# A change to a kernel

A Trainium2 kernel in raw Bass. Each change is traced through the code before it is run; then its result is given, and at the end why.

## The inputs

From the reference program:

~~~python
D_MODEL = 1024
BATCH = 1
SEQ = 256
DEPTH = 1
DEC_BATCH = 8
DEC_SEQ = 1
PAST_LEN = 2048
PAGE_SIZE = 128
N_BRANCH = 4
BR_WIDTH = D_MODEL // 2
N_GROUPS = 4
GROUP_CH = BR_WIDTH // N_GROUPS
CHUNK = 128
CONV_B_WIDTH = 3
POOL_WINDOWS = (2, 4, 8, 16)
POOL_STATE = max(POOL_WINDOWS) - 1
CONF_WIDTH = 31
N_EXPERTS = 64
TOP_K = 8
N_EXPERT_GROUPS = 8
TOPK_GROUPS = 4
D_EXPERT = D_MODEL // 4
D_SHARED = D_EXPERT
ROUTED_SCALE = 2.5
EPS = 1e-6
A_COLS = 2 * BR_WIDTH
B_COLS = 3 * BR_WIDTH
C_COLS = BR_WIDTH
D_COLS = 2 * BR_WIDTH
G_COLS = N_BRANCH * D_MODEL
IN_COLS = A_COLS + B_COLS + C_COLS + D_COLS + G_COLS
IN_SPLITS = (A_COLS, A_COLS + B_COLS, A_COLS + B_COLS + C_COLS, A_COLS + B_COLS + C_COLS + D_COLS)
kernel_name = "hybrid_gated_conv_pool_chunkmlp_moe_decoder_step"
~~~

The reference program's inputs, by name, type and shape:

~~~text
x_prompt: float32 [1, 256, 1024]
x_sample: float32 [8, 1, 1024]
state_conv: float32 [1, 8, 2, 512]
state_pool: float32 [1, 8, 15, 512]
state_conf: float32 [1, 8, 30, 512]
c_prompt: float32 [1, 1024]
c_sample: float32 [8, 1024]
ada_w: float32 [1, 1024, 6144]
ada_b: float32 [1, 6144]
norm1_g: float32 [1, 1024]
norm2_g: float32 [1, 1024]
w_in: float32 [1, 1024, 8192]
sgu_ln_g: float32 [1, 512]
sgu_ln_b: float32 [1, 512]
sgu_w: float32 [1, 4, 128, 128]
sgu_b: float32 [1, 4, 128]
conv_w: float32 [1, 3, 512]
pool_w: float32 [1, 4, 128, 128]
pool_scale: float32 [1, 512]
conf_w: float32 [1, 31, 512]
conf_b: float32 [1, 512]
conf_ln_g: float32 [1, 512]
conf_ln_b: float32 [1, 512]
w_branch: float32 [1, 4, 512, 1024]
w_out: float32 [1, 1024, 1024]
router_w: float32 [1, 1024, 64]
router_bias: float32 [1, 64]
e_gate: float32 [1, 64, 1024, 256]
e_up: float32 [1, 64, 1024, 256]
e_down: float32 [1, 64, 256, 1024]
s_gate: float32 [1, 1024, 256]
s_up: float32 [1, 1024, 256]
s_down: float32 [1, 256, 1024]
final_g: float32 [1024]
~~~

## The kernel

This version passes the check below. Parts that the changes do not touch are left out, as marked.

~~~python
from contextlib import ExitStack
import numpy as np
import concourse.bass as bass
from concourse import mybir
F32 = mybir.dt.float32
F32R = mybir.dt.float32r
I32 = mybir.dt.int32
BF16 = mybir.dt.bfloat16
ALU = mybir.AluOpType
ACT = mybir.ActivationFunctionType
AX = mybir.AxisListType
P = 128
D = 1024
# ... lines 14 to 17 left out
NS = 8
TOK = SEQ + NS
TILES = [(0, P), (P, P), (2 * P, NS)]
NC_ROWS = NS + 1
HC, HP, HF = 2, 15, 30
NE = 64
NG = 8
TOPG = 4
FE = D // 4
EPS = 1e-6
ROUTED_SCALE = 2.5
BLK = 512
UNIT = BLK // 2
ADA_TILE = 32
ADA_COLS = BLK // 4
# ... lines 33 to 42 left out
FIRST_BRANCH = SPLIT_AT["win", 8 + 2 * BR_ORDER[0], 0]
PER_BRANCH = 6
# ... lines 45 to 48 left out
FINAL_ORDER = (2, 0, 1)
X2_AT = {t: MIX_JOBS.index((t, 1)) + 1 for t in MIX_ORDER}
LIST_BANK = 7
# ... lines 52 to 103 left out
CAP = P
ROUNDS = -(-TOK // CAP)
UNROLL = 4
NPARAM = 8
HALF = CAP // 2
QUARTER = CAP // 4
FIXED = 4
GROUPS = NE // UNROLL - 1
ROWS_OF_JOB = (CAP, QUARTER, HALF, QUARTER)
# ... lines 113 to 118 stand in the diff
def bass_decoder_step(nc, x_prompt, x_sample, state_conv, state_pool, state_conf, c_prompt, c_sample,
                      ada_w, ada_b, norm1_g, norm2_g, w_in, sgu_ln_g, sgu_ln_b, sgu_w, sgu_b,
                      conv_w, pool_w, pool_scale, conf_w, conf_b, conf_ln_g, conf_ln_b,
# ... lines 122 to 125 left out
    with ExitStack() as ctx:
        def sb(name, shape, dt=F32):
            return ctx.enter_context(nc.sbuf_tensor(name, shape, dt))
        twins = {}
        def sb_twin(name, shape):
            t = sb(name, shape)
            at = nc.sbuf_base - 4 * int(np.prod(shape[1:]))
# ... lines 133 to 138 left out
        psum = ctx.enter_context(nc.psum_tensor("psum", [P, NBANK, 512], F32))
        wexp = sb_twin("wexp", [P, UNROLL, SLOTF])
# ... lines 141 to 144 left out
        def take(n):
            at = used[0]
# ... lines 147 to 161 left out
        x_sb = sb("x_sb", [P, 3, D])
        xn = sb_twin("xn", [P, 3, D])
        hT = sb_twin("hT", [P, KT, TOK])
        mod_room = sb("mod_room", [P, 4 * D])
        mod = mod_room[0:NC_ROWS, :]
        bc = sb("bc", [P, 4, D])
# ... lines 168 to 187 left out
        ident = sb("ident", [P, P])
# ... lines 189 to 220 left out
        cnt_f = sb("cnt_f", [P, 2])
        cnt_i = sb("cnt_i", [P, 1], I32)
        tokid_i = sb("tokid_i", [P, 3], I32)
# ... lines 224 to 229 stand in the diff
        wsr = bc[:, 0, 0:BR].rearrange("p (g q) -> p g q", g=CT)
        st_rows = bc[:, 3, :].rearrange("p (a c) -> p a c", a=2)
        st_conf, st_conv, st_pool = st_rows[:, 0, :], st_rows[:, 1, :], bc[:, 1, 0:BR]
        y_rows = mT[:, :, :].rearrange("p k t -> p (k t)")[:, 0:2 * D].rearrange("p (b d) -> p b d", b=2)
        xg = [xn[:, 0, :], xn[:, 1, :], xn[:, 2, :], bc[:, 2, :]]
        used[0] = 0
        def in_mid(n):
            at = CT * TOK + used[0]
            used[0] += n
            assert at + n <= 4 * D
            return mid[:, at:at + n]
        slot_gate = in_mid(6 * NE).rearrange("p (t a e) -> p t a e", t=3, a=2)
        slot_gate_T = in_mid(3 * P).rearrange("p (t c) -> p t c", t=3)
# ... lines 243 to 248 stand in the diff
        order_large_i = posm[:, 0:2, :].rearrange("p t e -> p (t e)").bitcast(I32)
        order_half_i, order_quarter_i = posm[:, 2, :].bitcast(I32), sel[:, 2, :].bitcast(I32)
        expert_i = sel[:, 0:2, :].rearrange("p a e -> p (a e)").bitcast(I32)
# ... lines 252 to 258 left out
        v_cols = sg[:, 0:CT, :]
        squares = early[:, AT_CGP:AT_CGP + D]
        spare_hi = [early[:, AT_GLUP:AT_GLUP + KT * UNIT], early[:, AT_YBR1:AT_YBR1 + KT * UNIT]]
# ... lines 262 to 272 stand in the diff
        bank_free = [sem(f"bank_free{b}") for b in range(NBANK)]
# ... lines 274 to 280 stand in the diff
                   x_norm h_split v_ready ws_ready ld_param pooled_ready g2_rows dconv_ready sq_ready
                   y_split m_split sel_ready h_raw oh_ready list_done shared_taken act_ready
                    tact_done x_oh x_list x_xgt x_gu x_act x_tact x_actT
# ... lines 284 to 286 left out
        S = {n: sem(n) for n in names}
        fin_ld = [sem(f"fin_ld{t}") for t in range(3)]
# ... lines 289 to 293 left out
        def await_full(eng, name):
            b, before = bank_of(name)
            eng.wait_ge(bank_full[b], before + 1)
            return psum[:, b, :]
        def free(ins, name):
            return ins.then_inc(bank_free[bank_of(name)[0]], 1)
        def await_freed(eng, name):
            b, before = bank_of(name)
            eng.wait_ge(bank_free[b], before + 1)
        def rows_of(i, t, n, a, b):
            return mod[0:n, i * D + a:i * D + b] if t == 2 else bc[0:n, i, a:b]
        def need(eng, sem_, value):
            if not isinstance(value, int) or value > 0:
                eng.wait_ge(sem_, value)
        def unit_source(kind, j, h):
# ... lines 309 to 311 left out
            at = j * BLK + h * UNIT
# ... lines 313 to 328 left out
        def await_unit(eng, u):
            i = SPLIT_AT[u]
            eng.wait_ge(ring_full[i % RING], 16 * (i // RING + 1))
        w_gu = [wexp[:, s, 0:4096].rearrange("p (a k f) -> p k a f", a=2, k=KT) for s in range(UNROLL)]
        w_dn = [wexp[:, s, 4096:6144].rearrange("p (j n) -> p j n", j=2) for s in range(UNROLL)]
        def rows_used(i, j):
            return CAP if isinstance(i, int) and i == 0 else ROWS_OF_JOB[j]
        def shared_piece_at(i, j):
            m = UNROLL * (i - SHARED_FROM) + j if isinstance(i, int) else -1
            return m if 0 <= m < 6 else None
        def slots_of(i, j):
            return max(rows_used(i, j), HALF)
# ... lines 341 to 356 stand in the diff
            sp.dma_start(crow[0:NS], c_sample).then_inc(S["ld_c"], 16)
            sp.dma_start(crow[NS:NC_ROWS], c_prompt).then_inc(S["ld_c"], 16)
            def load(dst, src, name):
# ... lines 360 to 363 left out
            def load_parameters():
                await_full(sp, ("modT", 3))
# ... lines 366 to 382 left out
            for i, u in enumerate(SPLIT):
                if i < RING:
                    await_full(sp, ("ada", i // 2))
                else:
                    await_full(sp, last_job(SPLIT[i - RING], 1))
# ... lines 388 to 390 left out
                n, at = divmod(i - FIRST_BRANCH, PER_BRANCH)
                if i >= FIRST_BRANCH:
# ... lines 393 to 397 left out
                    if 0 < n < 4 and at == 2:
                        await_full(sp, ("ada", 3 + 2 * n))
                        load_ada(4 + 2 * n)
                    if n < 4 and at == 5:
                        await_full(sp, ("ada", 4 + 2 * n))
                        load_ada(5 + 2 * n)
            await_full(sp, ("ada", 11))
# ... lines 405 to 411 stand in the diff
            sp.wait_ge(S["h2_ready"], 1)
            sp.dma_start(sh_dn, s_down[0].rearrange("(p j) n -> p j n", j=2)).then_inc(S["sh_down_load"], 16)
            def rows_of_expert(view, e):
                return view[e] if isinstance(e, int) else view[bass.ds(e, 1)].rearrange("e p n -> (e p) n")
            def expert_of(i, j):
                if isinstance(i, int) and i == 0:
                    return j
                at = UNROLL * i + j
                entry = order_i[0:1, at:at + 1] if isinstance(i, int) else order_i[0:1, bass.ds(at, 1)]
                return sp.value_load(entry, min_val=0, max_val=NE - 1)
            def load_gate_up(e, s):
                sp.dma_start(wexp[:, s, 0:2048], rows_of_expert(gate_v, e)).then_inc(gu_full[s], 16)
                sp.dma_start(wexp[:, s, 2048:4096], rows_of_expert(up_v, e)).then_inc(gu_full[s], 16)
            def load_down(e, s):
                sp.dma_start(wexp[:, s, 4096:6144], rows_of_expert(down_v, e)).then_inc(down_full[s], 16)
            sp.wait_ge(S["h2_stored"], 3 * 16)
# ... lines 428 to 436 left out
            def reload(i, s):
                n = UNROLL * i + s
                e = expert_of(i, s)
                sp.wait_ge(S["up_done"], n - 3)
# ... lines 441 to 445 left out
                sp.wait_ge(S["down_done"], 2 * (n - 4))
# ... lines 447 to 454 left out
            sp.wait_ge(S["down_done"], 2 * (NE - 4))
            load_down(final, UNROLL - 1)
            def extra(r, job, n):
                sp.wait_ge(S["x_xt"], n + 1)
# ... lines 459 to 471 stand in the diff
                dst = y_sample[:, 0, :] if t == 2 else y_prompt[0, t0:t0 + n, :]
                sp.dma_start(dst, x_sb[0:n, t, :]).then_inc(S["out_done"], 16)
            sp.wait_ge(S["out_done"], 3 * 16)
        @block.gpsimd
        def _(pool):
            n_chain = [0]
            def link(ins):
                n_chain[0] += 1
                ins.then_inc(S["pool_chain"], 1)
                pool.wait_ge(S["pool_chain"], n_chain[0])
            g = nc.gpsimd
            link(g.memset(ident[:], 0.0))
            g.affine_select(out=ident[:], in_=ident[:], compare_op=ALU.not_equal, fill=1.0, base=0,
                            pattern=[[-1, P]], channel_multiplier=1).then_inc(S["consts"], 1)
# ... lines 486 to 492 left out
            g.affine_select(out=lower[:], in_=lower[:], compare_op=ALU.is_ge, fill=0.0, base=-1,
                            pattern=[[1, P]], channel_multiplier=-1)
            g.affine_select(out=trig[:], in_=trig[:], compare_op=ALU.is_ge, fill=0.0, base=-1,
                            pattern=[[1, NG], [-1, NG]], channel_multiplier=0)
            g.affine_select(out=valid[:], in_=valid[:], compare_op=ALU.is_ge, fill=0.0, base=TOK - 1,
                            pattern=[[-P, 3]], channel_multiplier=-1)
            g.iota(iota_i, pattern=[[1, 16]], base=0, channel_multiplier=0)
            g.iota(order_large_i.rearrange("p (a b m l) -> p a b m l", a=2, b=2, m=8), pattern=[[8, 2], [64, 2], [1, 8], [16, 4]],
                   base=0, channel_multiplier=0)
# ... lines 502 to 519 left out
            g.affine_select(out=wsr, in_=wsr, compare_op=ALU.is_ge, fill=0.0, base=0,
                            pattern=[[0, CT], [-1, P]], channel_multiplier=1).then_inc(S["wg_masked"], 1)
# ... lines 522 to 525 left out
            def spread(i):
# ... lines 527 to 533 left out
                g.dma_start(h_table[i:i + 1], mod[NS:NC_ROWS, i * D:(i + 1) * D]).then_inc(S["row_out"], 16)
                pool.wait_ge(S["row_out"], 16 * (i + 1))
                need(pool, S["rows_spread"], 16 * i)
                g.dma_start(bc[:, i, :], h_table[i:i + 1, :].to_broadcast([P, D])).then_inc(S["rows_spread"], 16)
            for i in range(4):
                spread(i)
            pool.wait_ge(S["rows_spread"], 4 * 16)
            for m, t in enumerate(MIX_ORDER):
                t0, n = TILES[t]
# ... lines 543 to 549 stand in the diff
                e = UNROLL * i + j
                pool.wait_ge(S["lst_ready"], e + 1)
                need(pool, S["xt_done"], e - 3)
                pool.sem_inc(S["dma_may_go"], 1)
# ... lines 554 to 557 left out
            def scatter(i, j):
                e = UNROLL * i + j
                pool.wait_ge(S["scatter_row_ready"], e + 1)
                need(pool, S["scattered"], 16 * e)
                pool.wait_ge(S["ys_act"], e + 1)
                pool.wait_ge(S["ys_dve"], e + 1)
                pool.sem_inc(S["dma_may_go"], 1)
                n = rows_used(i, j)
                g.indirect_dma_start(out=y_even, out_offset=bass.IndirectOffsetOnAxis(ap=scatter_row[0:n, j, :].bitcast(mybir.dt.uint32), axis=0),
                                     in_=y_rows[0:n, j % 2, :], in_offset=None,
                                     bounds_check=last_token, oob_is_err=False, compute_op=ALU.add).then_inc(S["scattered"], 16)
            await_full(pool, ("h2T", MIX_ORDER[-1], 1))
            for j in range(UNROLL):
# ... lines 571 to 579 stand in the diff
            body(0, first=True)
            body(1)
            for i in range(2, SHARED_FROM + 2):
                body(i)
# ... lines 584 to 592 stand in the diff
                g.indirect_dma_start(out=xg[0], out_offset=None, in_=h_table,
                                     in_offset=bass.IndirectOffsetOnAxis(ap=idx[:, 0, 0:1].bitcast(mybir.dt.uint32), axis=0),
# ... lines 595 to 607 stand in the diff
        @block.tensor
        def _(pe):
            mm = nc.tensor.matmul
# ... lines 611 to 725 left out
            for n, k in enumerate(BR_ORDER):
# ... lines 727 to 743 left out
                for d in range(KT):
# ... lines 745 to 748 left out
                    at = d % 2 * P
# ... lines 750 to 753 left out
            def turn_h(t):
                t0, n = TILES[t]
# ... lines 756 to 761 left out
            for t, j in MIX_JOBS:
                t0, n = TILES[t]
# ... lines 764 to 776 left out
            def logits(out, t, ks):
                t0, n = TILES[t]
# ... lines 779 to 837 left out
            def shared_down(m):
                t, h = divmod(m, 2)
                t0, n = TILES[t]
# ... lines 841 to 875 left out
            def turn_act(i, j):
                e = UNROLL * i + j
                pe.wait_ge(S["act_ready"], e + 1)
                need(pe, S["actT_ready"], e)
                if rows_used(i, j) == QUARTER:
                    turn(psum[:, 2, 0:P], act[:, j % 2, 0:P], P).then_inc(S["tact_done"], 1)
                    return
                for h in range(2):
                    last = turn(psum[:, 2, h * P:(h + 1) * P], act[:, j % 2, h:FE:2], P)
                last.then_inc(S["tact_done"], 1)
            def down(i, j):
                e = UNROLL * i + j
                a, w = actT[:, j % 2], w_dn[j]
                pe.wait_ge(S["actT_ready"], e + 1)
                pe.wait_ge(down_full[j], 16 * (i + 1))
                need(pe, S["ys_act"], e)
                if rows_used(i, j) == QUARTER:
                    need(pe, S["ys_dve"], e)
                    for f in range(2):
                        for q in range(4):
                            last = mm(psum[q * QUARTER:(q + 1) * QUARTER, 3 + q // 2, 0:FE], a[:, f, 0:QUARTER], w[:, f, q * FE:(q + 1) * FE],
                                      start=(f == 0), stop=(f == 1), tile_position=(0, q * QUARTER))
                            if f and q % 2:
                                last.then_inc(S["down_done"], 1)
                elif rows_used(i, j) == CAP:
                    for h in range(2):
                        if h:
                            need(pe, S["ys_dve"], e)
                        for f in range(2):
                            last = mm(psum[:, 3 + h, :], a[:, f, :], w[:, f, h * BLK:(h + 1) * BLK], start=(f == 0), stop=(f == 1))
                        last.then_inc(S["down_done"], 1)
                else:
                    need(pe, S["ys_dve"], e)
                    for f in range(2):
                        left = mm(psum[HALF:CAP, 3, :], a[:, f, 0:HALF], w[:, f, 0:BLK], start=(f == 0), stop=(f == 1), tile_position=(0, HALF))
                        if f:
                            left.then_inc(S["down_done"], 1)
                        right = mm(psum[0:HALF, 4, :], a[:, f, 0:HALF], w[:, f, BLK:], start=(f == 0), stop=(f == 1), tile_position=(0, 0))
                    right.then_inc(S["down_done"], 1)
# ... lines 915 to 919 left out
            def sort():
                pe.wait_ge(S["sort_back"], 1)
                pe.wait_ge(S["sort_rank"], 1)
# ... lines 923 to 928 stand in the diff
                    pi, pj = (i if j else i - 1), (j - 1) % UNROLL
                    up(i, j, (0, 1, 2, 3))
                    if prev:
                        if first and j == 1:
                            pe.wait_ge(S["job_ready"], 1)
                        if shared_piece_at(pi, pj) is not None:
                            pe.wait_ge(S["shared_taken"], shared_piece_at(pi, pj) + 1)
                        turn_act(pi, pj)
                    else:
                        turn_for_sort()
                    up(i, j, (4, 5, 6, 7))
                    if not (last and j == UNROLL - 1):
                        turn_rows(i if j < 3 else i + 1, (j + 1) % UNROLL)
                    if prev:
                        down(pi, pj)
                    else:
                        sort()
                    if not last:
# ... lines 947 to 952 stand in the diff
            for i in range(2, SHARED_FROM + 2):
# ... lines 954 to 962 stand in the diff
                    rhs = tab_job[:, t, :, :].rearrange("p e c -> p (e c)")[:, bass.ds(LISTC * e, LISTC)]
                    last = mm(psum[:, LIST_BANK, 0:LISTC], oh_job[:, 0, t, :], rhs, start=(t == 0), stop=(t == 2))
                last.then_inc(S["x_list"], 1)
# ... lines 966 to 968 left out
                last.then_inc(S["x_xt"], 1)
                pe.wait_ge(S["x_xgt"], n + 1)
                pe.wait_ge(S["x_w"], 48 * n + 48)
# ... lines 972 to 975 left out
                for h in range(2):
                    last = turn(psum[:, 2, h * P:(h + 1) * P], act[:, 0, h:FE:2], P)
                last.then_inc(S["x_tact"], 1)
                pe.wait_ge(S["x_actT"], n + 1)
                for h in range(2):
# ... lines 981 to 987 stand in the diff
            def link(ins):
                n_chain[0] += 1
                ins.then_inc(S["act_chain"], 1)
                ac.wait_ge(S["act_chain"], n_chain[0])
            def load(dst, src, name):
                ac.dma_start(dst, src).then_inc(S[name], 16)
            F = nc.scalar.activation
# ... lines 995 to 998 left out
            F(crow[:, :], crow[:, :], ACT.Silu).then_inc(S["c_silu"], 1)
# ... lines 1000 to 1004 left out
            def row_norm(src_sem, value, done):
# ... lines 1006 to 1009 left out
                F(st[:, :, 1], st[:, :, 0], ACT.Sqrt, scale=1.0 / D, bias=epsc[:, 0:1]).then_inc(done, 1)
# ... lines 1011 to 1013 left out
            def split_until(end):
                for m in range(n_split[0], min(end, 2 * len(SPLIT))):
# ... lines 1016 to 1020 left out
                    elif u == ("out", 0, 1):
                        await_full(ac, ("pr", 1, KT - 1))
# ... lines 1023 to 1120 left out
            def h2_out(t):
                t0, n = TILES[t]
# ... lines 1123 to 1125 left out
            for m, t in enumerate(MIX_ORDER):
                t0, n = TILES[t]
# ... lines 1128 to 1142 left out
            for j in range(2):
                b = await_full(ac, ("shared_gate", j))
                free(F(sh_silu[:, j, :], b[:, 0:TOK], ACT.Silu), ("shared_gate", j))
            def rows_out(i, j):
# ... lines 1147 to 1150 left out
                F(xgT[j % 2][:, 0:4, 0:n], psum[:, 5, :].rearrange("p (k c) -> p k c", k=4)[:, :, 0:n], ACT.Copy).then_inc(S["xgt_act"], 1)
            def act_out(i, j):
                e = UNROLL * i + j
                n = rows_used(i, j)
                ac.wait_ge(S["tact_done"], e + 1)
                need(ac, S["down_done"], 2 * e - 2)
                at = HALF if n == QUARTER else 2 * P
                F(actT[:, j % 2, :, 0:n], psum[:, 2, 0:at].rearrange("p (h c) -> p h c", h=2)[:, :, 0:n], ACT.Copy).then_inc(S["actT_ready"], 1)
            def gate_out(i, j):
# ... lines 1160 to 1162 left out
                ac.wait_ge(S["up_done"], e + 1)
                need(ac, S["act_ready"], e - 1)
                F(silu[0:n, j % 2, 0:width], psum[CAP - n:CAP, j % 2, 0:width], ACT.Silu).then_inc(S["silu_ready"], 1)
            def y_out(i, j):
                e = UNROLL * i + j
                n = rows_used(i, j)
                ac.wait_ge(S["down_done"], 2 * e + 1)
                need(ac, S["scattered"], 16 * (e - 1))
                if n == QUARTER:
                    for q in range(2):
                        last = F(y_rows[0:n, j % 2, q * FE:(q + 1) * FE], psum[q * n:(q + 1) * n, 3, 0:FE], ACT.Copy)
# ... lines 1174 to 1179 stand in the diff
                    pi, pj = (i if j else i - 1), (j - 1) % UNROLL
                    if prev:
                        act_out(pi, pj)
# ... lines 1183 to 1189 stand in the diff
            body(0, first=True)
            body(1)
            for i in range(2, SHARED_FROM + 2):
# ... lines 1193 to 1207 stand in the diff
                ac.wait_ge(S["fin_red"], m + 1)
                link(F(xn[0:n, t, :], x_sb[0:n, t, :], ACT.Square, accum_out=st[0:n, t, 0:1]))
                F(st[0:n, t, 1:2], st[0:n, t, 0:1], ACT.Sqrt, scale=1.0 / D, bias=epsc[0:n, 0:1]).then_inc(S["fin_sq"], 1)
        @block.vector
        def _(ve):
            n_chain = [0]
            V = nc.vector
            def mark(ins):
                n_chain[0] += 1
                ins.then_inc(S["dve_chain"], 1)
                return n_chain[0]
            def link(ins):
                ve.wait_ge(S["dve_chain"], mark(ins))
# ... lines 1221 to 1238 left out
            b = await_full(ve, "cT")
# ... lines 1240 to 1249 left out
            def ada_out(j):
                b = await_full(ve, ("ada", j))
                for q in range(4):
                    at = (j if j < 4 else j - 4) * BLK + q * ADA_COLS
# ... lines 1254 to 1258 left out
            def gain_out(j):
                b = await_full(ve, ("modT", j))
                gain = prm[:, :, R_N1G + j - 2:R_N1G + j - 1].to_broadcast([P, CT, NC_ROWS])
                ins = V.scalar_tensor_tensor(G1[:, CT * (j - 2):CT * (j - 1), :], b[:, 0:CT * NC_ROWS].rearrange("p (c r) -> p c r", c=CT), 1.0, gain,
# ... lines 1263 to 1441 left out
            for n, k in enumerate(BR_ORDER):
# ... lines 1443 to 1467 left out
                for d in range(KT):
# ... lines 1469 to 1479 left out
                    if n:
                        await_freed(ve, ("pr", k, d))
                        ins = V.tensor_tensor(mT[:, d - 1:d + 1, :], mT[:, d - 1:d + 1, :], sg[:, d - 1:d + 1, :], ALU.add)
# ... lines 1483 to 1494 left out
            for t, j in MIX_JOBS:
                t0, n = TILES[t]
# ... lines 1497 to 1563 left out
            def one_hot(i, j):
# ... lines 1565 to 1567 left out
                at, hot = (posm, oh) if isinstance(i, int) and i == 0 else (posm_job, oh_job)
# ... lines 1569 to 1582 left out
                    V.tensor_copy(gcol[0:n, j, :], b[:, 1:2]).then_inc(S["lst_ready"], 1)
                else:
                    V.tensor_scalar(idx[0:n, j, :], b[:, 0:1], b[:, 1:2], BIG, ALU.add, ALU.add)
                    V.tensor_scalar(gcol[0:n, j, :], b[:, 2:3], b[:, 3:4], b[:, 4:5], ALU.add, ALU.add).then_inc(S["lst_ready"], 1)
            def keep_scatter_row(i, j):
                e = UNROLL * i + j
                ve.wait_ge(S["lst_ready"], e + 1)
                need(ve, S["scattered"], 16 * (e - 3))
                n = rows_used(i, j)
                V.tensor_copy(scatter_row[0:n, j, :], idx[0:n, j, :]).then_inc(S["scatter_row_ready"], 1)
            def rows_out(i, j):
# ... lines 1594 to 1597 left out
                V.tensor_copy(xgT[j % 2][:, 4:8, 0:n], psum[:, 6, :].rearrange("p (k c) -> p k c", k=4)[:, :, 0:n]).then_inc(S["xgt_dve"], 1)
            def rows_beyond():
# ... lines 1600 to 1604 left out
                V.tensor_copy(cnt_i[:], cnt_f[:, 0:1]).then_inc(S["cnt_ready"], 1)
            def gated(i, j):
# ... lines 1607 to 1612 left out
                V.scalar_tensor_tensor(act[0:n, j % 2, 0:width], b, gcol[0:n, j, :], silu[0:n, j % 2, 0:width],
                                       ALU.mult, ALU.mult).then_inc(S["act_ready"], 1)
            def y_out(i, j):
                e = UNROLL * i + j
                ve.wait_ge(S["down_done"], 2 * e + 2)
                need(ve, S["scattered"], 16 * (e - 1))
                n = rows_used(i, j)
                if n == QUARTER:
                    for q in (2, 3):
                        last = V.tensor_copy(y_rows[0:n, j % 2, q * FE:(q + 1) * FE], psum[q * n:(q + 1) * n, 4, 0:FE])
# ... lines 1623 to 1628 stand in the diff
                    V.tensor_scalar(tab_job[:, t, :, 1], tokid[:, t:t + 1].to_broadcast([P, NE]), BIG - float(TOK_HI * (t // 2)), None, ALU.add)
                V.memset(tab_job[:, :, :, 5], 0.0)
                V.tensor_copy(slot_gate[:, :, 0, :], posm[:])
# ... lines 1632 to 1653 left out
            def body(i, first=False, last=False):
                for j in range(UNROLL):
                    prev = not (first and j == 0)
                    pi, pj = (i if j else i - 1), (j - 1) % UNROLL
                    if not prev:
# ... lines 1659 to 1669 stand in the diff
                        one_hot(i + 1, j)
                    if not last:
# ... lines 1672 to 1677 stand in the diff
                t, h = divmod(m, 2)
                n, a = TILES[t][1], slice(h * BLK, (h + 1) * BLK)
                if m == 0:
                    ve.wait_ge(S["rows_spread"], 4 * 16)
                ve.wait_ge(S["shared_done"], m + 1)
                V.tensor_tensor(sh_part[0:n], psum[0:n, 2, :], rows_of(3, t, n, a.start, a.stop), ALU.mult).then_inc(S["shared_taken"], 1)
                ve.wait_ge(S["shared_taken"], m + 1)
                link(V.tensor_tensor(x_sb[0:n, t, a], x_sb[0:n, t, a], sh_part[0:n], ALU.add))
            def shared_act(j):
                b = await_full(ve, ("shared_up", j))
                await_freed(ve, ("shared_gate", j))
                free(V.tensor_tensor(sh_actT[:, j, :], b[:, 0:TOK], sh_silu[:, j, :], ALU.mult), ("shared_up", j))
# ... lines 1690 to 1701 left out
            body(0, first=True)
            body(1)
            for i in range(2, SHARED_FROM + 2):
# ... lines 1705 to 1712 stand in the diff
                    last = V.tensor_scalar(by_job[:, :, :, j], by_job[:, :, :, j], float(CAP - rows), None, ALU.add)
                last.then_inc(S["x_shift"], 1)
                ve.wait_ge(S["x_shift"], 1)
            def extra(r, e, n):
# ... lines 1717 to 1723 left out
                ve.wait_ge(S["x_xt"], n + 1)
                V.tensor_copy(xgT[0], psum[:, 5:7, :].rearrange("p b (k c) -> p (b k) c", k=4)).then_inc(S["x_xgt"], 1)
                ve.wait_ge(S["x_silu"], n + 1)
                V.scalar_tensor_tensor(act[:, 0, :], psum[:, 0, FE:2 * FE], gcol[:, 0, :], silu[:, 0, :], ALU.mult, ALU.mult).then_inc(S["x_act"], 1)
# ... lines 1728 to 1739 stand in the diff
                ve.wait_ge(S["fin_sq"], m + 1)
                link(V.reciprocal(st[0:n, t, 2:3], st[0:n, t, 1:2]))
                V.scalar_tensor_tensor(x_sb[0:n, t, :], x_sb[0:n, t, :], st[0:n, t, 2:3], fing[0:n, :], ALU.mult, ALU.mult).then_inc(S["fin_ready"], 1)
# ... lines 1743 to 1761 left out
    args.append(nc.dram_tensor("y_even", (TOK, D), F32, kind="Internal").ap())
    args.append(nc.dram_tensor("y_odd", (TOK, D), F32, kind="Internal").ap())
# ... lines 1764 to 1766 left out
~~~

## The check

Each version is built for the chip and then run in the instruction-level simulator with its race detector on. The run must end, and the outputs must be finite and agree with the reference within bounds. A version can fail by a data race, a semaphore race, a deadlock, NaN or inf, wrong values, a read of memory that it has not written, or a refusal by the build. The simulator fills memory that was never written with NaN and refuses most reads of bytes that still belong to an earlier tile.

## Change 1, to the kernel above

~~~diff
--- before.py
+++ after.py
@@ -113,6 +113,12 @@
 LARGE = FIXED + GROUPS
 SHARED_FROM = 3
 RANK_SCALE = float(1 << 20)
+LAST = NE // UNROLL - 1
+SCATTERED = NE - UNROLL
+LAST_ROWS_AT = (0, 0, HALF, QUARTER)
+LAST_BANKS = ((5, 6), (0, 1))
+SAMPLE_BANK = LIST_BANK
+SAMPLE_TILE = 32
 SLOTF = 2 * KT * FE + 2 * D
 LISTC = 6
 TOK_HI = 256
@@ -224,6 +230,7 @@
         idx = sb("idx", [P, UNROLL, 1], I32)
         scatter_row = sb("scatter_row", [P, UNROLL, 1], I32)
         gcol = sb("gcol", [P, UNROLL, 1])
+        token_of = sb("token_of", [P, 2])
         hist = mT[:, :, :].rearrange("p k t -> p (k t)")[:, 0:4 * BR].rearrange("p (n c) -> p n c", n=4)
         hTf = hT[:, :, :].rearrange("p k t -> p (k t)")
         prow = bc[0:NPROW, 3, 0:BR]
@@ -243,6 +250,7 @@
         posm_job = in_mid(3 * NE).rearrange("p (t e) -> p t e", t=3)
         tab_job = in_mid(3 * NE * LISTC // 2).bitcast(BF16).rearrange("p (t e c) -> p t e c", t=3, c=LISTC)
         oh_job = in_mid(3 * P).bitcast(BF16).rearrange("p (b t c) -> p b t c", b=2, t=3)
+        token_order = in_mid(TOK)
         rest = slot_gate[:, :, 0, :]
         rank_of_job_i, key_bias_i = msk[:, 0, :].bitcast(I32), msk[:, 1, :].bitcast(I32)
         iota_i = bsd[:, 0, 0:16].bitcast(I32)
@@ -262,11 +270,13 @@
         silu = hTf[:, 0:512].rearrange("p (b f) -> p b f", b=2)
         act = hTf[:, 512:1024].rearrange("p (b f) -> p b f", b=2)
         actT = hTf[:, 1024:1536].rearrange("p (b j c) -> p b j c", b=2, j=2)
+        to_token = hTf[:, 1536:1536 + 2 * TOK].rearrange("p (a t) -> p a t", a=2)
         mTf = mT[:, :, :].rearrange("p k t -> p (k t)")
         sh_silu = mTf[:, 0:2 * TOK].rearrange("p (j t) -> p j t", j=2)
         sh_actT = bc[:, 0, 0:2 * TOK].rearrange("p (j t) -> p j t", j=2)
         sh_part = mod_room[:, 2 * D:2 * D + BLK]
         sh_dn = mod_room[:, 0:2 * D].rearrange("p (j n) -> p j n", j=2)
+        raw_rows = mod_room[:, 0:2 * D].rearrange("p (a d) -> p a d", a=2)
         fing = bc[:, 1, :]
         oh = bc[:, 1, 0:6 * P].rearrange("p (b t c) -> p b t c", b=2, t=3)
         bank_full = [sem(f"bank_full{b}") for b in range(NBANK)]
@@ -274,7 +284,7 @@
         ring_full = [sem(f"ring_full{s}") for s in range(RING)]
         ada_full = [sem(f"ada_full{s}") for s in range(4)]
         names = """cnt_ready ld_c ya_ready v_stored row_out rows_spread sh_load ld_mod2 consts tables_zero x2_sq
-                   sh_down_load h2_stored up_done down_done shared_done x_xt x_w moe_done
+                   sh_down_load h2_stored up_done down_done shared_done x_xt x_w tokens_in to_token_ready bank3_copied bank4_gated last_sum x_fin x_added
                    fin_ready out_done pool_chain ld_stage wg_masked states_done w_hi w_lo h2_ready
                    lst_ready xt_done dma_may_go scatter_row_ready ys_act ys_dve x2_ready
                    ld_fin x_idx x_gat x_y x_sc scattered st_stored c_silu
@@ -341,16 +351,22 @@
         gate_v = e_gate[0].rearrange("e (p k) f -> e p (k f)", k=KT)
         up_v = e_up[0].rearrange("e (p k) f -> e p (k f)", k=KT)
         down_v = e_down[0].rearrange("e (p j) n -> e p (j n)", j=2)
-        fin_y = wexp[:, 1, 0:3 * D].rearrange("p (t d) -> p t d", t=3)
-        def extra_passes(eng, step, prepare=None):
+        fin_y, fin_extra = [wexp[:, r, 0:3 * D].rearrange("p (t d) -> p t d", t=3) for r in (1, 2)]
+        def longest_list(eng):
             eng.wait_ge(S["cnt_ready"], 1)
-            longest = eng.value_load(cnt_i[0:1, 0:1], min_val=0, max_val=TOK)
+            return eng.value_load(cnt_i[0:1, 0:1], min_val=0, max_val=TOK)
+        def extra_passes(eng, longest, step, prepare=None, finish=None):
             with eng.If(longest > CAP):
                 if prepare:
                     prepare()
                 for r in range(1, ROUNDS):
                     with eng.Fori(0, NE) as e:
                         step(r, e, NE * (r - 1) + e)
+                if finish:
+                    finish()
+        def rows_of_last(j):
+            n = rows_used(LAST, j)
+            return slice(LAST_ROWS_AT[j], LAST_ROWS_AT[j] + n)
         block = ctx.enter_context(nc.Block())
         @block.sync
         def _(sp):
@@ -405,7 +421,7 @@
             for a, w in enumerate((s_gate, s_up)):
                 sp.dma_start(sh_gu[:, :, a, :], w[0].rearrange("(p k) f -> p k f", k=KT)).then_inc(S["sh_load"], 16)
             sp.wait_ge(S["consts"], 2)
-            for table in (y_even,):
+            for table in (y_even, y_odd):
                 for t0, p, a in ((0, P, 2), (SEQ, NS, 1)):
                     sp.dma_start(table[t0:t0 + p * a].rearrange("(p a) (b c) -> p (a b) c", p=p, c=P),
                                  zeros[0:p, :].unsqueeze(1).to_broadcast([p, a * KT, P])).then_inc(S["tables_zero"], 16)
@@ -459,13 +475,12 @@
                 e = sp.value_load(order_i[0:1, bass.ds(job, 1)], min_val=0, max_val=NE - 1)
                 for at, view in ((0, gate_v), (2048, up_v), (4096, down_v)):
                     sp.dma_start(wexp[:, 0, at:at + 2048], view[bass.ds(e, 1)].rearrange("e p n -> (e p) n")).then_inc(S["x_w"], 16)
+            def load_added():
+                sp.wait_ge(S["x_sc"], 16 * NE * (ROUNDS - 1))
+                for t, (t0, n) in enumerate(TILES):
+                    sp.dma_start(fin_extra[0:n, t], y_odd[t0:t0 + n]).then_inc(S["x_fin"], 16)
             sp.wait_ge(S["down_done"], 2 * NE)
-            extra_passes(sp, extra)
-            sp.wait_ge(S["moe_done"], 1)
-            sp.wait_ge(S["scattered"], 16 * NE)
-            for t in FINAL_ORDER:
-                t0, n = TILES[t]
-                sp.dma_start(fin_y[0:n, t], y_even[t0:t0 + n]).then_inc(fin_ld[t], 16)
+            extra_passes(sp, longest_list(sp), extra, finish=load_added)
             for m, t in enumerate(FINAL_ORDER):
                 t0, n = TILES[t]
                 sp.wait_ge(S["fin_ready"], m + 1)
@@ -543,7 +558,7 @@
                 pool.wait_ge(S["h2_ready"], m + 1)
                 g.dma_start(h_table[t0:t0 + n], xn[0:n, t, :]).then_inc(S["h2_stored"], 16)
             pool.wait_ge(S["h2_stored"], 3 * 16)
-            pool.wait_ge(S["tables_zero"], 2 * 16)
+            pool.wait_ge(S["tables_zero"], 4 * 16)
             last_token = pool.alloc_register("last_token")
             pool.reg_mov(last_token, TOK - 1)
             def gather(i, j):
@@ -571,9 +586,11 @@
                 gather(0, j)
             pool.wait_ge(S["x2_ready"], 6)
             g.dma_start(fing, final_g.rearrange("(a d) -> a d", a=1).to_broadcast([P, D])).then_inc(S["ld_fin"], 16)
+            await_full(pool, ("shared_up", 1))
+            g.iota(token_order.bitcast(I32), pattern=[[1, TOK]], base=0, channel_multiplier=0).then_inc(S["tokens_in"], 1)
             def body(i, first=False, last=False):
                 for j in range(UNROLL):
-                    if not (first and j == 0):
+                    if not (first and j == 0) and not (last and j):
                         scatter(i if j else i - 1, (j - 1) % UNROLL)
                     if not last:
                         gather(i + 1, j)
@@ -584,9 +601,11 @@
             with pool.Fori(SHARED_FROM + 2, NE // UNROLL - 1) as i:
                 body(i)
             body(NE // UNROLL - 1, last=True)
-            scatter(NE // UNROLL - 1, UNROLL - 1)
-            def all_scattered():
-                pool.wait_ge(S["scattered"], 16 * NE)
+            pool.wait_ge(S["scattered"], 16 * SCATTERED)
+            pool.wait_ge(S["up_done"], UNROLL * LAST + 2)
+            for t in FINAL_ORDER:
+                t0, n = TILES[t]
+                g.dma_start(fin_y[0:n, t], y_even[t0:t0 + n]).then_inc(fin_ld[t], 16)
             def extra(r, e, n):
                 pool.wait_ge(S["x_idx"], n + 1)
                 pool.sem_inc(S["dma_may_go"], 1)
@@ -595,13 +614,11 @@
                                      bounds_check=last_token, oob_is_err=False).then_inc(S["x_gat"], 16)
                 pool.wait_ge(S["x_y"], n + 1)
                 pool.sem_inc(S["dma_may_go"], 1)
-                g.indirect_dma_start(out=y_even, out_offset=bass.IndirectOffsetOnAxis(ap=idx[:, 0, 0:1].bitcast(mybir.dt.uint32), axis=0),
+                g.indirect_dma_start(out=y_odd, out_offset=bass.IndirectOffsetOnAxis(ap=idx[:, 0, 0:1].bitcast(mybir.dt.uint32), axis=0),
                                      in_=y_rows[:, 0, :], in_offset=None,
                                      bounds_check=last_token, oob_is_err=False, compute_op=ALU.add).then_inc(S["x_sc"], 16)
                 pool.wait_ge(S["x_sc"], 16 * n + 16)
-            extra_passes(pool, extra, all_scattered)
-            pool.sem_inc(S["moe_done"], 1)
-            all_scattered()
+            extra_passes(pool, longest_list(pool), extra)
             pool.wait_ge(S["states_done"], 3 * 16)
             pool.wait_ge(S["v_stored"], 16)
             pool.wait_ge(S["st_stored"], 6 * 16)
@@ -923,6 +940,41 @@
                 for t in range(3):
                     mm(psum[:, 2, t * P:(t + 1) * P], slot_gate_T[:, t, :], to_job[:].rearrange("p a e -> p (a e)"), start=True, stop=True)
                 mm(psum[:, 2, 3 * P:3 * P + NE], expert[:, :], to_job[:, 0, :], start=True, stop=True).then_inc(S["sort_out"], 1)
+            def last_sum(a, t, h, first=False):
+                t0, n = TILES[t]
+                out = psum[SAMPLE_TILE * h:SAMPLE_TILE * h + n, SAMPLE_BANK, :] if t == 2 else psum[:, LAST_BANKS[t][h], :]
+                y = raw_rows if t == 2 else y_rows
+                return mm(out, to_token[:, a, t0:t0 + n], y[:, a, h * BLK:(h + 1) * BLK], start=first, stop=(a == 1),
+                          tile_position=(0, SAMPLE_TILE * h if t == 2 else 0))
+            def rows_ready(jobs):
+                pe.wait_ge(S["ys_act"], jobs)
+                pe.wait_ge(S["ys_dve"], jobs)
+            def first_sums_of_large():
+                rows_ready(UNROLL * LAST + 1)
+                pe.wait_ge(S["to_token_ready"], 1)
+                pe.wait_ge(S["xgt_act"], NE)
+                pe.wait_ge(S["xgt_dve"], NE)
+                for h in range(2):
+                    last_sum(0, 0, h, first=True)
+                pe.wait_ge(S["lst_ready"], NE)
+                for h in range(2):
+                    last_sum(0, 2, h, first=True)
+            def last_sums():
+                pe.wait_ge(S["act_ready"], NE - 1)
+                last_sum(0, 1, 0, first=True)
+                turn_act(LAST, UNROLL - 1)
+                down(LAST, UNROLL - 1)
+                pe.wait_ge(S["act_ready"], NE)
+                last_sum(0, 1, 1, first=True)
+                pe.wait_ge(fin_ld[2], 16)
+                for h in range(2):
+                    mm(psum[SAMPLE_TILE * h:SAMPLE_TILE * h + NS, SAMPLE_BANK, :], ident[0:NS, 0:NS], fin_y[0:NS, 2, h * BLK:(h + 1) * BLK],
+                       start=False, stop=False, tile_position=(0, SAMPLE_TILE * h))
+                rows_ready(NE)
+                pe.wait_ge(S["to_token_ready"], 2)
+                for t in FINAL_ORDER:
+                    for h in range(2):
+                        last_sum(1, t, h).then_inc(S["last_sum"], 1)
             def body(i, first=False, last=False):
                 for j in range(UNROLL):
                     prev = not (first and j == 0)
@@ -947,6 +999,8 @@
                         token_list(i + 1, j)
                     if shared_piece_at(i, j) is not None:
                         shared_down(shared_piece_at(i, j))
+                    if last and j == 2:
+                        first_sums_of_large()
             turn_rows(0, 0)
             body(0, first=True)
             body(1)
@@ -954,9 +1008,9 @@
                 body(i)
             with pe.Fori(SHARED_FROM + 2, NE // UNROLL - 1) as i:
                 body(i)
-            body(NE // UNROLL - 1, last=True)
-            turn_act(NE // UNROLL - 1, UNROLL - 1)
-            down(NE // UNROLL - 1, UNROLL - 1)
+            longest = longest_list(pe)
+            body(LAST, last=True)
+            last_sums()
             def extra(r, e, n):
                 pe.wait_ge(S["x_oh"], n + 1)
                 for t in range(3):
@@ -981,7 +1035,7 @@
                     for f in range(2):
                         last = mm(psum[:, 3 + h, :], actT[:, 0, f, :], w_dn[0][:, f, h * BLK:(h + 1) * BLK], start=(f == 0), stop=(f == 1))
                 last.then_inc(S["x_dn"], 1)
-            extra_passes(pe, extra)
+            extra_passes(pe, longest, extra)
         @block.scalar
         def _(ac):
             n_chain = [0]
@@ -1174,6 +1228,23 @@
                     last.then_inc(S["ys_act"], 1)
                     return
                 F(y_rows[0:n, j % 2, 0:BLK], psum[CAP - n:CAP, 3, :], ACT.Copy).then_inc(S["ys_act"], 1)
+            def raw_out(j):
+                e = UNROLL * LAST + j
+                n, a, rows = rows_used(LAST, j), min(j, 1), rows_of_last(j)
+                ac.wait_ge(S["down_done"], 2 * e + 1)
+                if n == QUARTER:
+                    for q in range(4):
+                        if q == 2:
+                            last.then_inc(S["bank3_copied"], 1)
+                            ac.wait_ge(S["down_done"], 2 * e + 2)
+                            ac.wait_ge(S["bank4_gated"], j + 1)
+                        last = F(raw_rows[rows, a, q * FE:(q + 1) * FE], psum[q * n:(q + 1) * n, 3 + q // 2, 0:FE], ACT.Copy)
+                else:
+                    F(raw_rows[rows, a, 0:BLK], psum[CAP - n:CAP, 3, :], ACT.Copy).then_inc(S["bank3_copied"], 1)
+                    ac.wait_ge(S["down_done"], 2 * e + 2)
+                    ac.wait_ge(S["bank4_gated"], j + 1)
+                    last = F(raw_rows[rows, a, BLK:D], psum[0:n, 4, :], ACT.Copy)
+                last.then_inc(S["ys_act"], 1)
             def body(i, first=False, last=False):
                 for j in range(UNROLL):
                     prev = not (first and j == 0)
@@ -1183,7 +1254,9 @@
                     gate_out(i, j)
                     if not (last and j == UNROLL - 1):
                         rows_out(i if j < 3 else i + 1, (j + 1) % UNROLL)
-                    if prev:
+                    if last and j:
+                        raw_out(pj)
+                    elif prev:
                         y_out(pi, pj)
             await_full(ac, ("shared_up", 1))
             rows_out(0, 0)
@@ -1193,15 +1266,16 @@
                 body(i)
             with ac.Fori(SHARED_FROM + 2, NE // UNROLL - 1) as i:
                 body(i)
-            body(NE // UNROLL - 1, last=True)
-            act_out(NE // UNROLL - 1, UNROLL - 1)
-            y_out(NE // UNROLL - 1, UNROLL - 1)
+            longest = longest_list(ac)
+            body(LAST, last=True)
+            act_out(LAST, UNROLL - 1)
+            raw_out(UNROLL - 1)
             def extra(r, e, n):
                 ac.wait_ge(S["x_gu"], n + 1)
                 F(silu[:, 0, :], psum[:, 0, 0:FE], ACT.Silu).then_inc(S["x_silu"], 1)
                 ac.wait_ge(S["x_tact"], n + 1)
                 F(actT[:, 0], psum[:, 2, 0:2 * P].rearrange("p (h c) -> p h c", h=2), ACT.Copy).then_inc(S["x_actT"], 1)
-            extra_passes(ac, extra)
+            extra_passes(ac, longest, extra, finish=lambda: ac.wait_ge(S["x_added"], 1))
             F(sqrt_first[:], epsc[:], ACT.Sqrt)
             for m, t in enumerate(FINAL_ORDER):
                 n = TILES[t][1]
@@ -1623,6 +1697,41 @@
                     last.then_inc(S["ys_dve"], 1)
                     return
                 V.tensor_copy(y_rows[0:n, j % 2, BLK:2 * BLK], psum[0:n, 4, :]).then_inc(S["ys_dve"], 1)
+            def gated_out(j):
+                e = UNROLL * LAST + j
+                n, a, rows = rows_used(LAST, j), min(j, 1), rows_of_last(j)
+                ve.wait_ge(S["down_done"], 2 * e + 2)
+                ve.wait_ge(S["scattered"], 16 * min(e - 1, SCATTERED))
+                def gate(c0, c1, p0, bank):
+                    return V.tensor_tensor(y_rows[rows, a, c0:c1], psum[p0:p0 + n, bank, 0:c1 - c0], bc[p0:p0 + n, 3, c0:c1], ALU.mult)
+                if n == QUARTER:
+                    for q in (2, 3):
+                        last = gate(q * FE, (q + 1) * FE, q * n, 4)
+                else:
+                    last = gate(BLK, D, 0, 4)
+                last.then_inc(S["bank4_gated"], 1)
+                ve.wait_ge(S["bank3_copied"], j + 1)
+                if n == QUARTER:
+                    for q in (0, 1):
+                        last = gate(q * FE, (q + 1) * FE, q * n, 3)
+                else:
+                    last = gate(0, BLK, CAP - n, 3)
+                last.then_inc(S["ys_dve"], 1)
+            def rows_to_tokens():
+                ve.wait_ge(S["lst_ready"], NE)
+                V.tensor_copy(token_of[:, 0:1], idx[:, 0, :])
+                for j in range(1, UNROLL):
+                    rows = rows_of_last(j)
+                    at = rows.start % HALF
+                    last = V.tensor_copy(token_of[rows, 1:2], idx[at:at + rows_used(LAST, j), j, :])
+                link(last)
+                for a in range(2):
+                    V.tensor_scalar(to_token[:, a, :], token_order, token_of[:, a:a + 1], None, ALU.is_equal).then_inc(S["to_token_ready"], 1)
+            def add_table(t):
+                n = TILES[t][1]
+                ve.wait_ge(fin_ld[t], 16)
+                link(V.tensor_tensor(fin_y[0:n, t], fin_y[0:n, t], rows_of(3, t, n, 0, D), ALU.mult))
+                mark(V.tensor_tensor(x_sb[0:n, t, :], x_sb[0:n, t, :], fin_y[0:n, t], ALU.add))
             def sort_in():
                 for t in range(3):
                     V.memset(tab_job[:, t, :, 0], float(TOK_HI * (t // 2)) - BIG)
@@ -1659,11 +1768,16 @@
                         sort_in()
                     elif not last:
                         one_hot(i + 1, j)
-                    keep_scatter_row(i, j)
+                    if not last:
+                        keep_scatter_row(i, j)
+                    elif j == 0:
+                        rows_to_tokens()
                     gated(i, j)
                     if not (last and j == UNROLL - 1):
                         rows_out(i if j < 3 else i + 1, (j + 1) % UNROLL)
-                    if prev:
+                    if last and j:
+                        gated_out(pj)
+                    elif prev:
                         y_out(pi, pj)
                     else:
                         sort_out()
@@ -1672,6 +1786,9 @@
                         list_out(i + 1, j)
                     if shared_piece_at(i, j) is not None:
                         take_shared(shared_piece_at(i, j))
+                    if last and j == 2:
+                        add_table(0)
+                        add_table(1)
                     if first and j == UNROLL - 1:
                         rows_beyond()
             def take_shared(m):
@@ -1705,8 +1822,11 @@
                 body(i)
             with ve.Fori(SHARED_FROM + 2, NE // UNROLL - 1) as i:
                 body(i)
-            body(NE // UNROLL - 1, last=True)
-            y_out(NE // UNROLL - 1, UNROLL - 1)
+            ve.wait_ge(S["tokens_in"], 1)
+            link(V.tensor_copy(token_order, token_order.bitcast(I32)))
+            longest = longest_list(ve)
+            body(LAST, last=True)
+            gated_out(UNROLL - 1)
             def shift_smaller():
                 by_job = posm_job[:, :, UNROLL:].rearrange("p t (i j) -> p t i j", j=UNROLL)
                 for j, rows in enumerate(ROWS_OF_JOB):
@@ -1728,12 +1848,30 @@
                 ve.wait_ge(S["x_dn"], n + 1)
                 V.tensor_copy(y_rows[:, 0, :].rearrange("p (b n) -> p b n", b=2), psum[:, 3:5, :]).then_inc(S["x_y"], 1)
                 ve.wait_ge(S["x_sc"], 16 * n + 16)
-            extra_passes(ve, extra, shift_smaller)
-            for t in FINAL_ORDER:
+            def add_extra():
+                ve.wait_ge(S["x_fin"], 3 * 16)
+                for t, (t0, n) in enumerate(TILES):
+                    link(V.tensor_tensor(fin_extra[0:n, t], fin_extra[0:n, t], rows_of(3, t, n, 0, D), ALU.mult))
+                    last = V.tensor_tensor(x_sb[0:n, t, :], x_sb[0:n, t, :], fin_extra[0:n, t], ALU.add)
+                last.then_inc(S["x_added"], 1)
+                ve.wait_ge(S["x_added"], 1)
+            ve.wait_ge(S["dve_chain"], n_chain[0])
+            for m, t in enumerate(FINAL_ORDER):
                 n = TILES[t][1]
-                ve.wait_ge(fin_ld[t], 16)
-                link(V.tensor_tensor(fin_y[0:n, t], fin_y[0:n, t], rows_of(3, t, n, 0, D), ALU.mult))
-                V.tensor_tensor(x_sb[0:n, t, :], x_sb[0:n, t, :], fin_y[0:n, t], ALU.add).then_inc(S["fin_red"], 1)
+                for h in range(2):
+                    a = slice(h * BLK, (h + 1) * BLK)
+                    ve.wait_ge(S["last_sum"], 2 * m + h + 1)
+                    if t == 2:
+                        p0 = SAMPLE_TILE * h
+                        last = V.tensor_tensor(fin_y[0:n, t, a], psum[p0:p0 + n, SAMPLE_BANK, :], rows_of(3, t, n, a.start, a.stop), ALU.mult)
+                    else:
+                        last = V.tensor_tensor(x_sb[0:n, t, a], x_sb[0:n, t, a], psum[0:n, LAST_BANKS[t][h], :], ALU.add)
+                if t == 2:
+                    link(last)
+                    last = V.tensor_tensor(x_sb[0:n, t, :], x_sb[0:n, t, :], fin_y[0:n, t], ALU.add)
+                last.then_inc(S["fin_red"], 1)
+            ve.wait_ge(S["fin_red"], 3)
+            extra_passes(ve, longest, extra, shift_smaller, add_extra)
             ve.wait_ge(S["ld_fin"], 16)
             for m, t in enumerate(FINAL_ORDER):
                 n = TILES[t][1]
~~~

### Trace

1. Hunks in order.
 - Constants: LAST=15, SCATTERED=60, LAST_ROWS_AT=(0,0,64,32), LAST_BANKS=((5,6),(0,1)), SAMPLE_BANK=7.
 - New buffer `token_of`; new views `token_order` (mid), `to_token` (hTf), `raw_rows` (mod_room), `fin_extra` (wexp slot 2).
 - Semaphores: `moe_done` out, seven in. `extra_passes` now takes the register and a `finish`.
 - SP zeros `y_odd` too, and its final loads move to Pool.
 - Pool drops the last four scatters; the extra passes scatter into `y_odd`.
 - PE gains `last_sum` and its callers.
 - ScalarE gains `raw_out`; VectorE gains `gated_out`, `rows_to_tokens`, `add_table`, the final sums and `add_extra`.

2. Space. The printed `in_mid` calls follow 4·264=1056: 384+384+192+576+384 ends at 2976, and +264 gives 3240, under 4096. `to_token` ends at 1536+528=2064 of 8·264=2112. `token_of` adds 8 bytes per partition; the SBUF total cannot be formed. `raw_rows` shares bytes with `sh_dn`. Its last reader is shared piece 5 in body 4, and `raw_out` first writes after `down_done` 121, later in PE order. `mod` columns 3D..4D stay untouched for `rows_of(3,2,...)`. Other users of mid and hTf sit in omitted lines.

3. Scatter counts. In body 15 Pool scatters only at j=0, e=59. That needs `scatter_row_ready` 60, given by `keep_scatter_row(14,3)`, and `ys_*` 60, given by `y_out` in body 15 at j=0. The total is 960 = `16 * SCATTERED`. `gated_out` waits 944 for j=0, whose half a=0 was last sent by job 58 (59·16=944). It waits 960 for j=1..3, whose half was last sent by job 59. The counts close.

4. Do the last rows cover both operands? a=0 takes rows 0:128 from job 60. a=1 takes 0:32 (j=1), 64:128 (j=2) and 32:64 (j=3). Every column of each is written in `y_rows` and in `raw_rows`. Half job: bank 3 from partition 64, bank 4 from partition 0, as `down` places them. Quarter: q·32 in bank 3+q//2. The new reads match.

5. `rows_to_tokens` reads `idx[at:at+n]` with at=32 for j=3, though that job has only 32 rows. Are idx rows 32:64 its list? `act_out` takes `psum[:,2,0:64]` as two halves of 32 for a quarter job, after `turn_act` turned 128 columns. So its act rows 0:64 hold two feature halves of the same tokens, gcol must be duplicated there, and `slots_of` gives 64. The `n` in `idx[0:n, j, :]` is in an omitted line, but gcol is written with the same `n`. The duplicate is therefore the token list. `lst_ready` 64 is reached at the end of body 14. Empty slots hold an id off the end, so they match nothing.

6. Could a zero coefficient meet NaN in an empty row? Formerly the bounds check dropped such rows; now they enter a contraction. All rows of `y_rows` and `raw_rows` are written, but an empty row derives from whatever lies in xg, for example xn[:,2] rows past 8. The earlier code already carried those rows through the transposes and `up`, where a never-written read or a NaN on the way would have failed its check. The initialising line is not printed. This stays a residual risk.

7. Banks 3 and 4 with two readers. ScalarE copies bank 3, increments `bank3_copied`, and waits `bank4_gated` j+1 before bank 4. VectorE gates bank 4 first, then waits `bank3_copied` j+1. Each increment precedes its engine's own wait, so there is neither cycle nor shared bank. PE: `down(15,0)` waits `ys_act` 60 for bank 3 and `ys_dve` 60 for bank 4, both from ordinary `y_out`. `down(15,1..3)` are quarter or half forms, which wait on both before writing anything.

8. New PSUM sums. Banks 5 and 6 wait `xgt_act`/`xgt_dve` 64, raised by `rows_out(15,3)` at j=2 on ScalarE and VectorE, after `turn_rows(15,3)` on PE. Bank 7 waits `lst_ready` 64. Bank 0 waits `act_ready` 63, meaning job 62 (bank 0) was consumed. Bank 1 waits 64. The sample groups start on quadrants 0 and 1 of bank 7; the Trainium skill's PSUM page confines a start's clearing to the written quadrants, so the second start does not hurt the first. VectorE reads partitions 0:8 while PE may write 32:40 of bank 7; the same page says different quadrants of a bank do not collide.

9. Operands: K=128, M=8 at column tile 0 or 32; the identity has K=8, M=8; N=512 fp32 fills one bank. VectorE's gate has one PSUM and one SBUF input. `add_table` takes both SBUF inputs from partition 0.

10. Loads into `fin_y` (slot 1, columns 0:3072) wait `up_done` 62, so job 61's gate and up weights have been read. They also wait `scattered` 960. VectorE waits `fin_ld[0]`, `fin_ld[1]` after j=2. Pool needs only `up(15,1)` and scatter 59, so no cycle. PE waits `fin_ld[2]` before the identity product. VectorE overwrites `fin_y[...,2,a]` only after `last_sum`, behind that read.

11. Arithmetic. Prompt: x + table·g + sums of gated rows, g being broadcast in bc[:,3]. Sample: (raw sums + table)·mod row, once. `last_sum` increments six times in the order of the waits 2m+h+1. `to_token_ready` 1 covers a=0 and 2 covers a=1. `token_order` is converted after `tokens_in`, linked before use.

12. Extra passes. VectorE enters after `fin_red` 3, and PE's extra waits `x_oh`, so the sum banks have been read. `y_odd` is zeroed under `tables_zero` 4·16. SP loads it after `x_sc` 2048 = 16·64·2, and `x_fin` reaches 48. ScalarE's finish waits `x_added` before it squares x_sb. `moe_done` has no printed waiter left.

13. Weighing: counts, banks and aliases close. Riskiest is the contraction over empty rows together with the hidden idx width. The latter is supported by `slots_of` and the quarter form of `act_out`. The new PSUM accesses close on `xgt_*`, `lst_ready` and `act_ready`. Forecast: it should pass; if not, NaN from a stale row or a hidden alias is likeliest.

Verdict before the run: it passes the check (chance of passing: 77 in 100).

### Result

The version deadlocked.

~~~text
DeadlockException: Deadlock detected!
simulate(): machine quiescent with 10 timeline(s) still parked — deadlock:
  Core 0: DVE waits for an instruction of its own.
  The program has branches, so an instruction said to be still to come may never run.
  Core 0: DVE is stuck at I-9086 (TensorScalarPtr, kernel.py:1880): dve_chain (Sem217) is 266 and must be >= 269. DVE I-9088 (Reciprocal, kernel.py:1879) would add 1, but comes 1 instruction after this wait, on the same engine; 1 more instruction would add to it.
  Core 0: SP is stuck at I-594 (DMACopy, kernel.py:488): fin_ready (Sem149) is 0 and must be >= 1. DVE I-9086 (TensorScalarPtr, kernel.py:1880) would add 1, but DVE is stuck at it; 2 more instructions would add to it.
  Core 0: PE is stuck at I-9104 (EventSemaphore): barrier_Pool_Activation_PE_DVE_SP_release (Sem97) is 0 and must be >= 1. PL I-9111 (EventSemaphore) would add 4, but comes 1 instruction after I-9110, where PL is stuck.
  Core 0: ACT is stuck at I-9102 (EventSemaphore, just after kernel.py:1284): barrier_Pool_Activation_PE_DVE_SP_release (Sem97) is 0 and must be >= 1. PL I-9111 (Ev
~~~

## Trying a fix

DVE's final gain step waits for `dve_chain` 269 and finds 266; SP's missing `fin_ready` and the barrier waits follow from that. The message is cut in ACT's line. `link` raises `n_chain` while the program is built, whether or not its instruction later runs. Change 1 puts `link(V.tensor_tensor(fin_extra...` in `add_extra`, called three times inside `eng.If(longest > CAP)`. With the branch skipped, those three increments never come, yet the first `link(V.reciprocal(...))` still counts them: 269 - 3 = 266. A repair must order each product before its addition without leaving the later waits a count that the skipped path does not reach. `x_added` is used only there: three products and the last addition make four, so both closing waits become 4. Dropping the order would race. No other printed branch body links.

~~~diff
--- before.py
+++ after.py
@@ -1276,5 +1276,5 @@
                 ac.wait_ge(S["x_tact"], n + 1)
                 F(actT[:, 0], psum[:, 2, 0:2 * P].rearrange("p (h c) -> p h c", h=2), ACT.Copy).then_inc(S["x_actT"], 1)
-            extra_passes(ac, longest, extra, finish=lambda: ac.wait_ge(S["x_added"], 1))
+            extra_passes(ac, longest, extra, finish=lambda: ac.wait_ge(S["x_added"], len(TILES) + 1))
             F(sqrt_first[:], epsc[:], ACT.Sqrt)
             for m, t in enumerate(FINAL_ORDER):
@@ -1852,8 +1852,9 @@
                 ve.wait_ge(S["x_fin"], 3 * 16)
                 for t, (t0, n) in enumerate(TILES):
-                    link(V.tensor_tensor(fin_extra[0:n, t], fin_extra[0:n, t], rows_of(3, t, n, 0, D), ALU.mult))
+                    V.tensor_tensor(fin_extra[0:n, t], fin_extra[0:n, t], rows_of(3, t, n, 0, D), ALU.mult).then_inc(S["x_added"], 1)
+                    ve.wait_ge(S["x_added"], t + 1)
                     last = V.tensor_tensor(x_sb[0:n, t, :], x_sb[0:n, t, :], fin_extra[0:n, t], ALU.add)
                 last.then_inc(S["x_added"], 1)
-                ve.wait_ge(S["x_added"], 1)
+                ve.wait_ge(S["x_added"], len(TILES) + 1)
             ve.wait_ge(S["dve_chain"], n_chain[0])
             for m, t in enumerate(FINAL_ORDER):
~~~

The chain count no longer depends on the branch, so the first reciprocal meets its wait and the two later ones follow. Inside the branch `x_added` goes 1, 2, 3 with a wait after each product, then 4 for the last addition, which VectorE and ScalarE both await. No buffer or semaphore is added. Left open are the output values, not compared before the deadlock, above all the empty rows in the new contraction; passing is likely. Chance of passing: 82 in 100.

The patched version passed the check.

The run confirms that the chain counts agree when the branch is skipped, and that the outputs then stay within the bounds; no run on a chip is shown. The patch cures the fault, adds no order beyond the link it replaces and gives up no part of the change. The failing run had skipped the branch, so the counts 1 to 4 of `x_added` inside it rest on the code, not on this result.

## Why change 1 failed

The rule comes from the code: a constant counted at build time for a wait outside a runtime `If` must be reached on the skipped path as well as on the taken one. Increments inside the `If` may be counted only if the other path makes as many.

Before the change, the printed lines of the conditional `extra` and `shift_smaller` waited on semaphores of their own, such as `x_shift` and `x_y`, and the final links stood outside the branch. Had the branch been taken, the counts would have matched.

A chip would hang too for inputs that leave `longest > CAP` false: the wait is unsatisfiable, which the Trainium skill's page "Debugging Trainium Hangs" names as a cause.

The trace in hindsight. Step 12 is incomplete, and there the fault was missed. It checked `y_odd`, `x_sc`, `x_fin` and `x_added`, then stopped, without tracing `link(V.tensor_tensor(fin_extra[0:n, t], ...))`. It followed only the path on which the extra passes run. The printed `mark`, `link`, the `If` in `extra_passes` and the later `link(V.reciprocal(st[0:n, t, 2:3], ...))` were enough to find the surplus.

In step 13's "counts, banks and aliases close", the word "counts" fell with it; the banks and aliases are the same in the patched version. The forecast of a pass in step 13, and of NaN or a hidden alias as the likeliest failure, did not hold either.

Step 11 was right about `token_order`: its link is outside the branch and sound, as are those in `add_table`.

Step 6 kept NaN from empty rows as a residual risk. The patched version has the same contraction and passes in the simulator. Step 3's count of 960 holds.

To carry over. When a change puts a helper that advances a build-time semaphore counter inside a runtime `If`, compute the next wait outside it for the skipped branch as well as the taken one.
